# A change to a kernel

A Trainium2 kernel in Tile. Each change is traced through the code before it is run; then its result is given, and at the end why.

## The inputs

From the reference program:

~~~python
D_MODEL = 1024
BATCH = 1
SEQ = 512
DEPTH = 2
SB_HEADS = 4
SB_DIM = 64
DIFF_HEADS = 4
DIFF_QK_DIM = 64
DIFF_V_DIM = 2 * DIFF_QK_DIM
MLA_HEADS = 4
MLA_NOPE = 64
MLA_ROPE = 32
MLA_V = 64
MLA_Q_RANK = 256
MLA_KV_RANK = 128
MIX_WIDTH = SB_HEADS * SB_DIM + DIFF_HEADS * DIFF_V_DIM + MLA_HEADS * MLA_V
W_IN_SPLITS = (
    SB_HEADS * SB_DIM,
    SB_HEADS * SB_DIM,
    SB_HEADS * SB_DIM,
    DIFF_HEADS * 2 * DIFF_QK_DIM,
    DIFF_HEADS * 2 * DIFF_QK_DIM,
    DIFF_HEADS * DIFF_V_DIM,
    MLA_Q_RANK,
    MLA_KV_RANK,
    MLA_ROPE,
)
W_IN_COLS = sum(W_IN_SPLITS)
D_FF = 2816
PLE_DIM = 256
ROPE_THETA = 500000.0
PARTIAL_ROT = DIFF_QK_DIM // 4
Q_BLOCK = 128
EPS = 1e-6
kernel_name = 'hybrid_sb_diff_mla_macaron_trunk'
_drawn_inputs = setup_inputs
def setup_inputs(seed: int = 0) -> dict:
    key = jax.random.key(seed)
    ks = jax.random.split(key, 32)
    f32 = jnp.float32
    def w(k, shape, fan_in):
        return jax.random.normal(k, shape, f32) * (fan_in ** -0.5)
    def gain(k, shape):
        return 1.0 + 0.02 * jax.random.normal(k, shape, f32)
    L, D = DEPTH, D_MODEL
    return {
        'x': jax.random.normal(ks[0], (BATCH, SEQ, D), f32),
        'p': jax.random.normal(ks[1], (DEPTH, BATCH, SEQ, PLE_DIM), f32),
        'positions': jnp.broadcast_to(jnp.arange(SEQ, dtype=jnp.int32), (BATCH, SEQ)),
        'norm_ffn1': gain(ks[2], (L, D)),
        'w_ffn1_gu': w(ks[3], (L, D, 2 * D_FF), D),
        'w_ffn1_down': w(ks[4], (L, D_FF, D), D_FF),
        'norm_mix': gain(ks[5], (L, D)),
        'w_in': w(ks[6], (L, D, W_IN_COLS), D),
        'mla_q_norm': gain(ks[7], (L, MLA_Q_RANK)),
        'mla_w_uq': w(ks[8], (L, MLA_Q_RANK, MLA_HEADS * (MLA_NOPE + MLA_ROPE)), MLA_Q_RANK),
        'mla_kv_norm': gain(ks[9], (L, MLA_KV_RANK)),
        'mla_w_ukv': w(ks[10], (L, MLA_KV_RANK, MLA_HEADS * (MLA_NOPE + MLA_V)), MLA_KV_RANK),
        'diff_lambda_q1': 0.1 * jax.random.normal(ks[11], (L, DIFF_QK_DIM), f32),
        'diff_lambda_k1': 0.1 * jax.random.normal(ks[12], (L, DIFF_QK_DIM), f32),
        'diff_lambda_q2': 0.1 * jax.random.normal(ks[13], (L, DIFF_QK_DIM), f32),
        'diff_lambda_k2': 0.1 * jax.random.normal(ks[14], (L, DIFF_QK_DIM), f32),
        'diff_subln': gain(ks[15], (L, DIFF_V_DIM)),
        'w_out': w(ks[16], (L, MIX_WIDTH, D), MIX_WIDTH),
        'norm_ffn2': gain(ks[17], (L, D)),
        'w_ffn2_gu': w(ks[18], (L, D, 2 * D_FF), D),
        'w_ffn2_down': w(ks[19], (L, D_FF, D), D_FF),
        'norm_ple': gain(ks[20], (L, D)),
        'w_ple_gate': w(ks[21], (L, D, D), D),
        'w_ple_proj': w(ks[22], (L, PLE_DIM, D), PLE_DIM),
        'norm_final': gain(ks[23], (D,)),
    }
def setup_inputs(seed=0):
    import zlib
    import numpy as np
    out = dict(_drawn_inputs(seed))
    spreads = {}
    factors = {'norm_ffn1': 4.646,
     'mla_q_norm': 8.0,
     'mla_kv_norm': 8.0,
     'diff_subln': 15.041,
     'norm_ffn2': 6.753,
     'norm_ple': 64.0,
     'norm_final': 8.46}
    for name, (base, spread) in spreads.items():
        noise = np.random.default_rng([zlib.crc32(name.encode()), seed]).standard_normal(out[name].shape)
        drawn = base * np.exp(spread * noise) if base else spread * noise
        out[name] = __import__('jax').numpy.asarray(drawn.astype(out[name].dtype))
    for name, factor in factors.items():
        out[name] = (out[name] * factor).astype(out[name].dtype)
    return out
~~~

## The kernel

This version passes the check below. Parts that the changes do not touch are left out, as marked.

~~~python
import math
import numpy as np
import concourse.bass as bass
import concourse.bacc as bacc
import concourse.tile as tile
from concourse import mybir
from concourse.bass_utils import run_bass_kernel_spmd
F32 = mybir.dt.float32
F32R = mybir.dt.float32r
I32 = mybir.dt.int32
AF = mybir.ActivationFunctionType
ALU = mybir.AluOpType
AX = mybir.AxisListType
PSUM = bass.MemoryType.PSUM
P = 128
S = 512
D = 1024
KD = D // P
FF = 2816
NJ = FF // P
HALVES = ((0, 11), (11, 22))
DEPTH = 2
EPS = 1e-6
HALF_ROWS = (slice(0, S // 2), slice(S // 2, S))
NEG = -1.0e30
INV_D = [float.fromhex(v) for v in (
    '0x1.0000000000000p+0', '0x1.8d27600000000p-3', '0x1.3411900000000p-5', '0x1.ddee9e0000000p-8',
    '0x1.72ba420000000p-10', '0x1.1f91f00000000p-12', '0x1.be21880000000p-15', '0x1.5a0f4e0000000p-17')]
INV_M = [float.fromhex(v) for v in (
# ... lines 30 to 33 left out
ORDER = ('sb', 'df', 'sv', 'lat', 'dv', 'heads', 'o0', 'o2', 'pp', 'o6')
KINDS = ('sb', 'df', 'ml')
def _chunk_plan():
    plan = []
    def ffn(n):
        for lo, hi in HALVES:
            for j in range(lo, hi):
                plan.append((('g', n, j), KD * P))
                plan.append((('v', n, j), KD * P))
            for m in range(KD):
                plan.append((('dn', n, lo, m, 0), 6 * P))
                plan.append((('dn', n, lo, m, 1), 5 * P))
    ffn(1)
    def out(k0, k1):
        step = 8 // (k1 - k0)
        return [(('out', k0, k1, m, m + step), 1024) for m in range(0, KD, step)]
# ... lines 50 to 65 left out
PLAN = _chunk_plan()
WCOLS = sum(c for _, c in PLAN)
def _layer_weights(z, l):
    def kt(w):
        return w.reshape(-1, P, w.shape[1]).transpose(1, 0, 2)
# ... lines 71 to 82 left out
    sv = np.concatenate([win[:, :, 512:768], win[:, :, 2688:2720]], axis=2)
    parts = []
    for key, cols in PLAN:
        t = key[0]
# ... lines 87 to 108 left out
        else:
            w = pg[:, :, key[1] * P:(key[1] + 1) * P]
        parts.append(np.ascontiguousarray(w).reshape(-1))
        assert parts[-1].size == P * cols, key
    return np.concatenate(parts)
GAINS = (('norm_ffn1', 8), ('norm_mix', 8), ('norm_ffn2', 8), ('norm_ple', 8),
         ('mla_q_norm', 2), ('mla_kv_norm', 1), ('diff_subln', 1))
GCOL = {}
# ... lines 117 to 122 left out
NG = _c + 8
# ... lines 124 to 150 left out
def _pieces(v, n):
    out = []
    for i in range(n):
        if i == n - 1:
            out.append(float(np.float32(v)))
        else:
            e = math.floor(math.log2(abs(v))) - 11
            p = math.floor(v / 2.0 ** e) * 2.0 ** e
            out.append(p)
            v -= p
    return out
class Clock:
    def __init__(self):
        self.now = {'PE': 0.0, 'DVE': 0.0, 'ACT': 0.0, 'DMA': 0.0}
        self.written, self.used, self.free = {}, {}, {}
    @staticmethod
    def name(ap):
        return ap.tensor.name
    def ready(self, ap, engine=None):
        t, by = self.written.get(self.name(ap), (0.0, engine))
        return t + (0.0 if by == engine else 0.2 if by == 'PE' else 0.13)
    def start(self, engine, outs, ins):
        return max([self.now[engine]] + [self.ready(a, engine) for a in ins]
                   + [self.free.get(self.name(a), 0.0) for a in outs])
    def run(self, engine, cost, outs, ins, after=0.0):
        end = self.start(engine, outs, ins) + cost
        self.now[engine] = end
        for a in outs:
            self.written[self.name(a)] = (max(end + after, self.written.get(self.name(a), (0.0,))[0]), engine)
        for a in outs + ins:
            self.used[self.name(a)] = max(end + after, self.used.get(self.name(a), 0.0))
class Meter:
    def __init__(self, eng, clock, name):
        self.eng, self.clock, self.name = eng, clock, name
    def __getattr__(self, method):
        f = getattr(self.eng, method)
        def call(*args, **kw):
            r = f(*args, **kw)
            aps = [(k, v) for k, v in list(enumerate(args)) + list(kw.items()) if hasattr(v, 'tensor')]
            outs = [v for k, v in aps if k in (0, 'out', 'accum_out')]
            ins = [v for k, v in aps if k not in (0, 'out', 'accum_out')]
            self.clock.run(self.name, self.cost(method, outs, ins, args), outs, ins)
            return r
        return call
    def cost(self, method, outs, ins, args):
        n = 1
        for d in outs[0].shape[1:]:
            n *= d
        if self.name == 'PE':
            if method == 'transpose':
                return 0.84e-3 * n
            return 0.42e-3 * n * (4 if ins[-1].dtype == F32 else 1)
        if self.name == 'ACT':
            return 0.06 + 0.84e-3 * n + (0.09 if len(ins) > 1 else 0.0)
        fast = method in ('tensor_scalar', 'tensor_copy') and ins[0].space != PSUM
        return 0.07 + (0.53e-3 if fast else 1.04e-3) * n
class Engines:
    def __init__(self, nc):
        self.clock = Clock()
        self.vector = Meter(nc.vector, self.clock, 'DVE')
        self.scalar = Meter(nc.scalar, self.clock, 'ACT')
        self.tensor = Meter(nc.tensor, self.clock, 'PE')
        self.gpsimd, self.sync = nc.gpsimd, nc.sync
class Norm:
    def __init__(self, body, name, l, operands=True):
        self.b, self.name, self.l, self.operands = body, name, l, operands
        self.x, self.ss, self.last = [], None, None
    def take(self, k):
        if self.operands:
            self.operand(k)
        self.square(k)
    def operand(self, k):
        b = self.b
        if k % 4 == 0:
            self.xh, self.xl = b.quad(name='xh'), b.quad(name='xl')
        xh, xl = self.xh[:, k % 4], self.xl[:, k % 4]
        b.split(xh, xl, b.res[k], b.gain(self.name, self.l, k))
        self.x.append((xh, xl))
    def square(self, k, cols=slice(None)):
        b = self.b
        if self.operands or k < KD - 1:
            sq = b.t2(name='sq')[:, cols]
            b.nc.scalar.activation(sq, b.res[k][:, cols], AF.Square)
        if k == 0:
            self.ss = sq
        elif not self.operands and k == KD - 1:
            self.last = b.t2(name='sql') if self.last is None else self.last
            b.nc.scalar.activation(self.last[:, cols], b.res[k][:, cols], AF.Square)
        else:
            ss = self.ss[:, cols]
            b.nc.vector.tensor_tensor(out=ss, in0=ss, in1=sq, op=ALU.add)
    def rstd(self):
        if self.ss is None:
            for k in range(KD):
                self.square(k)
        return self.b.rsqrt(self.b.colsum([self.ss]), D)
SETS = {AF.Silu: 'silu_and_others', AF.Sin: 'silu_and_others', AF.Sigmoid: 'sigmoid_and_others',
        AF.Exp: 'natural_log_exp_and_others', AF.Ln: 'natural_log_exp_and_others'}
BIAS = 0.5
WINDOW = 4
BANKS = {'bank': 4, 'bank2': 4}
class Body:
    def __init__(self, tc, ctx, a, out, depth=DEPTH):
        self.tc, self.nc, self.a, self.out, self.depth = tc, Engines(tc.nc), a, out, depth
        self.bare = tc.nc
        pool = lambda name, bufs, **kw: ctx.enter_context(tc.tile_pool(name=name, bufs=bufs, **kw))
# ... lines 257 to 278 left out
    def t2(self, shape=(P, S), dt=F32, name='t2'):
        return self.temps.tile(list(shape), dt, name=name, tag='t2')
    def quad(self, shape=(P, 4, S), dt=F32R, name='q8'):
        return self.quads.tile(list(shape), dt, name=name, tag='q8')
    def sm(self, w=1, name='sm'):
        return self.small.tile([P, w], F32, name=name, tag='sm')
    def act(self, out, in_, func, **kw):
        order = mybir.DependencyInfo(mybir.DependencyClass.NoSync, mybir.DependencyReason.DATA)
        if self.act_set != SETS[func]:
            self.act_set = SETS[func]
            self.act_load = self.bare.scalar.preload_act_table_set(self.act_set)
            self.nc.clock.now['ACT'] += 1.28
            for u in self.act_users:
                self.tc.add_manual_dep(self.act_load.ins, u.ins.name, order, reason='tables')
            self.act_users = []
        i = self.nc.scalar.activation(out, in_, func, **kw)
        self.tc.add_manual_dep(i.ins, self.act_load.ins.name, order, reason='tables')
        self.act_users = self.act_users[-23:] + [i]
    def slot(self, kind):
        used = self.nc.clock.used
        return min((used.get(n, 0.0), i) for i, n in enumerate(self.slots[kind]) if n not in self.held[kind])
    def bank(self, name='bank', kind='bank', hold=False):
        ps = (self.ps if kind == 'bank' else self.ps2).tile([P, S], F32, name=name, tag=kind)
        t, i = self.slot(kind)
        self.slots[kind][i] = ps.tensor.name
        self.nc.clock.free[ps.tensor.name] = t + 0.13
        if hold:
            self.held[kind].add(ps.tensor.name)
        return ps
    def bank2(self, name='bank', hold=False):
        return self.bank(name, 'bank2', hold)
    def done(self, ps):
        for held in self.held.values():
            held.discard(ps.tensor.name)
    @staticmethod
    def at_once(steps):
        while True:
            try:
                next(steps)
            except StopIteration as e:
                return e.value
    def room(self, kind):
        while len(self.held[kind]) >= BANKS[kind]:
            yield 'blocked'
        yield from self.after(self.slot(kind)[0] + 0.13)
    def when(self, *aps):
        yield from self.after(max(self.nc.clock.ready(a) for a in aps))
    def after(self, t):
        if self.nc.clock.now['PE'] < t:
            yield t
    def either(self, name='bank'):
        self.any_bank = (self.any_bank + 1) % 8
        return self.bank(name) if (self.any_bank + 1) * BANKS['bank'] // 8 > self.any_bank * BANKS['bank'] // 8 \
            else self.bank2(name)
    def lighter(self, out, in_):
        c = self.nc.clock
        t = {e: c.start(e, [out], [in_]) + m.cost('tensor_copy', [out], [in_], ())
             for e, m in (('ACT', self.nc.scalar), ('DVE', self.nc.vector))}
        t['DVE'] += BIAS
        return min(t, key=t.get)
    def copy(self, out, in_, scale=None):
        nc = self.nc
        if self.lighter(out, in_) == 'ACT':
            if scale is None:
                nc.scalar.copy(out=out, in_=in_)
            else:
                nc.scalar.activation(out, in_, AF.Copy, scale=scale)
        elif scale is None:
            nc.vector.tensor_copy(out, in_)
        else:
            nc.vector.tensor_scalar(out, in_, scale, None, op0=ALU.mult)
    def st2(self, dt=F32, name='st'):
        return self.stage.tile([P, S], dt, name=name, tag='st')
    def move(self, out, in_, queue=None):
        as_f32 = lambda a: a.bitcast(F32) if a.dtype == F32R else a
        (queue or self.nc.sync).dma_start(out=as_f32(out), in_=as_f32(in_))
        self.nc.clock.run('DMA', 0.5, [out], [in_], 4.6)
    def fetch(self, i):
        l, key, cols = self.chunks[i]
        raw = self.wp.tile([P, cols], F32, name='raw', tag='raw')
        o = self.offs[i]
        self.nc.sync.dma_start(out=raw, in_=self.a['wts'][l, o:o + P * cols].rearrange('(p c) -> p c', p=P))
        self.fetched[i] = raw
    def split_to(self, i):
        while self.next_load <= i:
            n = self.next_load
            while self.next_fetch <= min(n + 1, len(self.chunks) - 1):
                self.fetch(self.next_fetch)
                self.next_fetch += 1
            hi = self.wp.tile([P, self.chunks[n][2]], F32R, name='whi', tag='whi')
            lo = self.wp.tile([P, self.chunks[n][2]], F32R, name='wlo', tag='wlo')
            self.split(hi, lo, self.fetched.pop(n))
            self.loaded[n] = (hi, lo)
            self.next_load += 1
    def weights(self, l, key, ahead=2):
        i = self.next_use
        last = len(self.chunks) - 1
        assert self.chunks[i][:2] == (l, key), (self.chunks[i], l, key)
        self.split_to(min(i + ahead, last))
        self.next_use += 1
        return self.loaded.pop(i)
    def mm3(self, ps, wh, wl, xh, xl, start, stop):
        mm = self.nc.tensor.matmul
        mm(ps, wh, xh, start=start, stop=False)
        mm(ps, wh, xl, start=False, stop=False)
        mm(ps, wl, xh, start=False, stop=stop)
    def split(self, hi, lo, src, scale=None):
        nc = self.nc
        self.copy(hi, src, scale)
        if scale is None:
            nc.vector.tensor_tensor(out=lo, in0=src, in1=hi.bitcast(F32), op=ALU.subtract)
        else:
            nc.vector.scalar_tensor_tensor(lo, src, scale, hi.bitcast(F32), op0=ALU.mult, op1=ALU.subtract)
    def colsum(self, tiles, kind='bank'):
        ps = self.bank('sum', kind, hold=True)
        for i, t in enumerate(tiles):
            self.nc.tensor.matmul(ps, self.ones, t, start=i == 0, stop=i == len(tiles) - 1)
        return ps
    def rsqrt_steps(self, ps, n, y=None, t=None):
        nc = self.nc
        y = self.t2(name='ry') if y is None else y
        t = self.t2(name='rt') if t is None else t
        self.act(y, ps, AF.Ln, scale=1.0 / n, bias=self.eps)
        self.act(y, y, AF.Exp, scale=-0.5)
        nc.scalar.activation(t, y, AF.Square)
        yield from self.when(t)
        nc.vector.scalar_tensor_tensor(t, ps, n * EPS, t, op0=ALU.add, op1=ALU.mult)
        nc.vector.tensor_scalar(t, t, -0.5 / n, 1.5, op0=ALU.mult, op1=ALU.add)
        nc.vector.tensor_tensor(out=t, in0=y, in1=t, op=ALU.mult)
        self.done(ps)
        return t
    def rsqrt(self, ps, n):
        return self.at_once(self.rsqrt_steps(ps, n))
    def gain(self, name, l, k):
        c = GCOL[name, l] + k
        return self.gains[:, c:c + 1]
    def setup(self):
        nc, a = self.nc, self.a
        self.gains = self.const.tile([P, NG], F32, name='gains')
# ... lines 418 to 420 left out
        self.res = [self.const.tile([P, S], F32, name=f'res{k}') for k in range(KD)]
# ... lines 422 to 426 left out
        cst = self.cst = self.const.tile([P, 8 + P + P + S + 4 * P], F32, name='cst')
# ... lines 428 to 432 left out
        self.eps = self.const.tile([P, 1], F32, name='eps')
        nc.vector.memset(self.eps, EPS)
        self.ones = self.const.tile([P, P], F32, name='ones')
        nc.vector.memset(self.ones, 1.0)
    def setup_late(self):
# ... lines 438 to 444 left out
        for c in (0, 4):
            s, co = self.sincos(pos, self.cc[:, c:c + 1])
            st = self.const.tile([P, S], F32, name=f'sin{c}')
            nc.vector.tensor_scalar(st, s, self.cc[:, c + 1:c + 2], None, op0=ALU.mult)
            ct = self.const.tile([P, S], F32, name=f'cos{c}')
# ... lines 450 to 452 left out
        lam = self.const.tile([P, self.depth], F32, name='lam')
# ... lines 454 to 459 left out
        dot = self.sm(DEPTH * 2, name='ldot')
        nc.vector.tensor_reduce(out=dot, in_=pr.rearrange('p l f d -> p (l f) d'), axis=AX.X, op=ALU.add)
        self.act(dot, dot, AF.Exp)
        self.sub_gain = self.const.tile([P, self.depth], F32, name='sub_gain')
        for l in range(self.depth):
            li = 0.8 - 0.6 * math.exp(-0.3 * l)
            nc.vector.tensor_tensor(out=lam[:, l:l + 1], in0=dot[:, 2 * l:2 * l + 1],
                                    in1=dot[:, 2 * l + 1:2 * l + 2], op=ALU.subtract)
            nc.vector.tensor_scalar(lam[:, l:l + 1], lam[:, l:l + 1], li, None, op0=ALU.add)
            nc.vector.tensor_scalar(self.sub_gain[:, l:l + 1], self.gain('diff_subln', l, 0), 1.0 - li, None,
                                    op0=ALU.mult)
        self.lam = lam
    def sincos(self, pos, inv):
# ... lines 473 to 477 left out
        first = True
        for scale in (2.0 ** 11, 1.0):
            pc = _pieces(2.0 * math.pi * scale, 4)
            v.tensor_scalar(n, r, 1.0 / (2.0 * math.pi * scale), magic, op0=ALU.mult, op1=ALU.add)
            v.tensor_scalar(n, n, -magic, None, op0=ALU.add)
            for i, c in enumerate(pc):
                if i < 2:
                    v.scalar_tensor_tensor(r, n, -c, r, op0=ALU.mult, op1=ALU.add)
                elif first:
                    v.tensor_scalar(lo, n, -c, None, op0=ALU.mult)
                    first = False
                else:
                    v.scalar_tensor_tensor(lo, n, -c, lo, op0=ALU.mult, op1=ALU.add)
        v.tensor_tensor(out=r, in0=r, in1=lo, op=ALU.add)
        lim = 3.1415925
        v.tensor_scalar(r, r, -lim, lim, op0=ALU.max, op1=ALU.min)
        s, c = self.t2(name='sin'), self.t2(name='cos')
        self.act(s, r, AF.Sin)
        nc.scalar.activation(t, r, AF.Abs)
        v.tensor_scalar(t, t, -1.0, math.pi / 2.0, op0=ALU.mult, op1=ALU.add)
        self.act(c, t, AF.Sin)
        return s, c
    def ffn(self, l, n, norm, nxt, hook=None):
        nc = self.nc
        x, r = norm.x, None
        for half, (lo, hi) in enumerate(HALVES):
# ... lines 504 to 508 left out
            for j in range(lo, hi):
# ... lines 510 to 520 left out
                nc.vector.tensor_tensor(out=g, in0=banks[0], in1=r, op=ALU.mult)
                self.act(s, g, AF.Silu)
                nc.vector.tensor_tensor(out=v, in0=banks[1], in1=r, op=ALU.mult)
                nc.vector.tensor_tensor(out=v, in0=v, in1=s, op=ALU.mult)
# ... lines 525 to 527 left out
            for m in range(KD):
                ps = self.either('dn')
                k = 0
                for part in range(2):
                    wh, wl = self.weights(l, ('dn', n, lo, m, part))
                    for i in range(6 - part):
                        c = slice(i * P, (i + 1) * P)
                        self.mm3(ps, wh[:, c], wl[:, c], hid[k][0], hid[k][1], k == 0, k == 10)
                        k += 1
                nc.vector.scalar_tensor_tensor(self.res[m], ps, 0.5, self.res[m], op0=ALU.mult, op1=ALU.add)
                if half == 1:
                    nxt.take(m)
    def proj_t(self, l, key, x, box):
        yield from self.room('bank')
        wh, wl = self.weights(l, key)
        yield from self.when(wh, wl)
        ps = self.bank('pt')
        for k in range(KD):
            c = slice(k * P, (k + 1) * P)
            self.mm3(ps, wh[:, c], wl[:, c], x[k][0], x[k][1], k == 0, k == KD - 1)
            if k % 2:
                yield 'go'
        box.append(ps)
# ... lines 551 to 568 left out
                        yield 'go'
        return banks
    def stack_q(self, st, kind, q, h0):
        qh, ql = self.t2(dt=F32R, name='qh'), self.t2(dt=F32R, name='ql')
        self.split(qh, ql, q)
        def move():
            yield from self.when(qh, ql)
            for h in range(2):
                rows = slice(64 * h, 64 * h + 64)
                t = self.t2(dt=F32R, name='qs')
                self.move(t[0:64], qh[rows])
                self.move(t[64:128], ql[rows])
                st['q', kind, h0 + h] = t
        self.spawn(move())
    def stack_k(self, st, kind, k, h0):
        parts = self.t2(dt=F32R, name='kh'), self.t2(dt=F32R, name='kl')
        self.split(parts[0], parts[1], k)
        def move():
            yield from self.when(*parts)
            for h in range(2):
                rows = slice(64 * h, 64 * h + 64)
                dup = []
                for p in parts:
                    t = self.t2(dt=F32R, name='kdup')
                    self.move(t[0:64], p[rows])
                    self.move(t[64:128], p[rows])
                    dup.append(t)
                st['k', kind, h0 + h] = dup
        self.spawn(move())
    def scores(self, st, kind, h, qt):
        while ('q', kind, h) not in st or ('k', kind, h) not in st:
            yield 'blocked'
        qs, (khh, kll) = st['q', kind, h], st['k', kind, h]
        yield from self.when(qs, khh, kll)
        yield from self.room('bank2')
        ps = self.bank2('sc', hold=True)
        q0 = qt * P
        o = ps[:, 0:S - q0]
        self.nc.tensor.matmul(o, qs[:, q0:q0 + P], khh[:, q0:], start=True, stop=False)
        self.nc.tensor.matmul(o, qs[:, q0:q0 + P], kll[:, q0:], start=False, stop=True)
        return o
    def transposed(self, at, qt, a):
        nb = 4 - qt
        yield from self.when(a)
        yield from self.room('bank2')
        ps = self.bank2('tr')
        for b in range(nb):
            self.nc.tensor.transpose(ps[:, b * P:(b + 1) * P], a[:, b * P:(b + 1) * P], self.ident)
        src = ps[:, 0:nb * P].rearrange('p (b q) -> p b q', b=nb)
        sl = (slice(None), slice(qt, 4), slice(qt * P, (qt + 1) * P))
        self.copy(at[sl], src)
    def weighted(self, ps, at, v):
        for kt in (3, 2, 1, 0):
            n = (kt + 1) * P
            self.nc.tensor.matmul(ps[:, 0:n], v(kt), at[:, kt, 0:n], start=kt == 3, stop=kt == 0)
    def rotate(self, ps, tabs, apart, c=None):
        nc = self.nc
        sw = self.t2(name='rs')
        c = self.t2(name='rc') if c is None else c
        for g in range(0, P, apart):
            o = g ^ apart
            nc.scalar.copy(out=sw[g:g + apart], in_=ps[o:o + apart])
        nc.vector.tensor_tensor(out=c, in0=ps, in1=tabs[0], op=ALU.mult)
        nc.vector.tensor_tensor(out=sw, in0=sw, in1=tabs[1], op=ALU.mult)
        nc.vector.tensor_tensor(out=c, in0=c, in1=sw, op=ALU.add)
        return c
    def masked(self, ps, n, scale):
        z, nm = self.st2(name='e')[:, 0:n], self.sm(name='nm')
        self.nc.vector.tensor_tensor_reduce(out=z, in0=ps, in1=self.m_incl[:, 0:n], scale=-scale, scalar=3.0e38,
                                            op0=ALU.add, op1=ALU.min, accum_out=nm)
        self.done(ps)
        return z, nm
    def latents(self, l, x, st):
        nc = self.nc
        cq, sums = [], []
        for c in range(3):
            box = []
            yield from self.proj_t(l, ('in', 2304 + c * P), x, box)
            t = self.t2(name='lat')
            nc.vector.tensor_tensor(out=t, in0=box[0], in1=st['r'], op=ALU.mult)
            cq.append(t)
            sq = self.t2(name='sq')
            nc.scalar.activation(sq, t, AF.Square)
            sums.append(sq)
        def norms():
            yield from self.when(*sums)
            yield from self.room('bank2')
            rq = yield from self.rsqrt_steps(self.colsum(sums[0:2], 'bank2'), 256)
            yield from self.room('bank2')
            rk = yield from self.rsqrt_steps(self.colsum(sums[2:3], 'bank2'), 128)
            cn = []
            for c in range(3):
                t = cq[c]
                nc.vector.tensor_tensor(out=t, in0=t, in1=(rq, rk)[c // 2], op=ALU.mult)
                ch, cl = self.t2(dt=F32R, name='ch'), self.t2(dt=F32R, name='cl')
                g = self.gain('mla_q_norm', l, c) if c < 2 else self.gain('mla_kv_norm', l, 0)
                self.split(ch, cl, t, g)
                cn.append((ch, cl))
                yield 'go'
            st['cn'] = cn
        self.spawn(norms(), st['scores'])
    def latent_heads(self, l, st):
        nc = self.nc
        while 'cn' not in st:
            yield 'blocked'
        cn = st['cn']
        yield from self.when(*(t for c in cn for t in c))
        wq, wk = self.weights(l, ('uq',)), self.weights(l, ('ukv',))
        lq, lk = self.quad(dt=F32, name='latq'), self.quad((P, 2, S), F32, name='latk')
        yield from self.when(*wq, *wk)
        yield from self.room('bank')
        ps = self.bank('kpe')
        for t in range(4):
            nc.tensor.transpose(ps[:, t * P:(t + 1) * P], st['pe'][:, t], self.ident)
        self.rotate(ps, self.rope_m, 32, lq[:, 3])
        yield 'go'
        for m in (2, 0, 1):
            yield from self.room('bank')
            ps = self.bank('uq')
            for k in range(2):
                c = slice(k * 384 + m * P, k * 384 + (m + 1) * P)
                self.mm3(ps, wq[0][:, c], wq[1][:, c], cn[k][0], cn[k][1], k == 0, k == 1)
            if m == 2:
                self.rotate(ps, self.rope_m, 32, lq[:, m])
            else:
                self.copy(lq[:, m], ps)
            yield 'go'
        for m in range(2):
            yield from self.room('bank')
            ps = self.bank('uk')
            c = slice(m * P, (m + 1) * P)
            self.mm3(ps, wk[0][:, c], wk[1][:, c], cn[2][0], cn[2][1], True, True)
            self.copy(lk[:, m], ps)
            yield 'go'
        st['vm'] = self.quad((P, 4, 256), F32, name='vm')
        for t in range(4):
            yield from self.room('bank')
            ps = self.bank('uv')
            ts = slice(t * P, (t + 1) * P)
            mm = nc.tensor.matmul
            mm(ps[:, 0:256], cn[2][0][:, ts], wk[0][:, 256:512], start=True, stop=False)
            mm(ps[:, 0:256], cn[2][0][:, ts], wk[1][:, 256:512], start=False, stop=False)
            mm(ps[:, 0:256], cn[2][1][:, ts], wk[0][:, 256:512], start=False, stop=True)
            self.copy(st['vm'][:, t], ps[:, 0:256])
            yield 'go'
        st['lat'] = lq, lk
    def latent_ops(self, h, lat):
        lq, lk = lat
        pair, odd = h // 2, h % 2
        rows = slice(64 * odd, 64 * odd + 64)
        a, b = (slice(0, 64), slice(64, P))
        q, k = self.t2(name='qlat'), self.t2(name='klat')
        self.move(q[a], lq[rows, pair])
        self.move(q[b], lq[64 * pair:64 * pair + 64, 2])
        self.move(k[a], lk[rows, pair])
        self.move(k[b], lq[rows, 3])
        return q, k
    def diff_qk(self, l, x, st):
        st['scratch'] = s = self.dram.tile([2, 2, 64, 8, S], F32, name='scratch', tag='scratch')
        for m in range(4):
            for i, c in enumerate((768, 1280)):
                box = []
                yield from self.proj_t(l, ('in', c + m * P), x, box)
                hi, lo = self.t2(dt=F32R, name='dh'), self.t2(dt=F32R, name='dl')
                if m == 0:
                    t = self.rotate(box[0], st['rope'], 64)
                else:
                    t = self.t2(name='dp')
                    self.nc.vector.tensor_tensor(out=t, in0=box[0], in1=st['r'], op=ALU.mult)
                self.split(hi, lo, t)
                self.spawn(self.store(s, m, i, (hi, lo), st))
    def store(self, s, m, i, parts, st):
        yield from self.when(*parts)
        for p, t in enumerate(parts):
            self.move(s[i, p, 16 * m:16 * m + 16].rearrange('d c t -> (d c) t'), t)
        st['stored'] = st.get('stored', 0) + 1
    def diff_ops(self, st, h):
        s, hc = st['scratch'], slice(2 * h, 2 * h + 2)
        a, b = slice(0, 64), slice(64, P)
        q, kh, kl = (self.pairs.tile([P, 2, S], F32R, name='dops', tag='pr') for _ in range(3))
        self.move(q, s[0, :, :, hc].rearrange('p d c t -> (p d) c t'), self.nc.gpsimd)
        for t, half, p in ((kh, a, 0), (kh, b, 0), (kl, a, 1), (kl, b, 1)):
            self.move(t[half], s[1, p, :, hc], self.nc.gpsimd)
        for c in range(2):
            st['q', 'df', 2 * h + c], st['k', 'df', 2 * h + c] = q[:, c], (kh[:, c], kl[:, c])
    def out_proj(self, l, k0, k1, mixed, nxt=None):
        step = 8 // (k1 - k0)
        for m0 in range(0, KD, step):
            wh, wl = self.weights(l, ('out', k0, k1, m0, m0 + step))
            for m in range(m0, m0 + step):
                yield from self.room('bank')
                ps = self.bank('wo')
                for k in range(k0, k1):
                    yield from self.when(wh, wl, *mixed[k])
                    o = ((k - k0) * step + m - m0) * P
                    c = slice(o, o + P)
                    self.mm3(ps, wh[:, c], wl[:, c], mixed[k][0], mixed[k][1], k == k0, k == k1 - 1)
                    yield 'go'
                self.nc.vector.tensor_tensor(out=self.res[m], in0=ps, in1=self.res[m], op=ALU.add)
                if nxt:
                    nxt.take(m)
    def ple_proj(self, l, st):
        pin = []
        for k in range(2):
            t = self.t2(name='pin')
            self.nc.gpsimd.dma_start(out=t, in_=self.a['pT'][l, k * P:(k + 1) * P, :])
            ph, pl = self.t2(dt=F32R, name='ph'), self.t2(dt=F32R, name='pl')
            self.split(ph, pl, t)
            pin.append((ph, pl))
        st['ple'] = []
        for m0 in range(0, KD, 4):
            wh, wl = self.weights(l, ('pp', m0, m0 + 4))
            for m in range(4):
                yield from self.room('bank')
                yield from self.when(wh, wl, *pin[0], *pin[1])
                ps = self.bank('pp')
                for k in range(2):
                    c = slice((k * 4 + m) * P, (k * 4 + m + 1) * P)
                    self.mm3(ps, wh[:, c], wl[:, c], pin[k][0], pin[k][1], k == 0, k == 1)
                t = self.t2(name='ppj')
                self.copy(t, ps)
                st['ple'].append(t)
                yield 'go'
    def sb_stage(self, st, h, qt):
        nc = self.nc
        n = S - qt * P
        z = yield from self.scores(st, 'sb', h, qt)
        nc.vector.tensor_tensor(out=z[:, 0:P], in0=z[:, 0:P], in1=self.m_strict, op=ALU.add)
        run, beta = self.st2(name='run')[:, 0:n], self.st2(name='beta')[:, 0:n]
        self.act(run, z, AF.Sigmoid, scale=-0.125)
        self.act(beta, z, AF.Sigmoid, scale=0.125)
        self.done(z)
        yield from self.when(run)
        nc.vector.tensor_tensor_scan(run, run, run, 1.0, ALU.mult, ALU.min)
        yield from self.when(beta)
        nc.vector.tensor_tensor(out=beta[:, 1:n], in0=beta[:, 1:n], in1=run[:, 0:n - 1], op=ALU.mult)
        st['weights', 'sb', h, qt] = beta
    def diff_stage(self, st, l, h, qt):
        nc = self.nc
        n = S - qt * P
        z = []
        for c in range(2):
            ps = yield from self.scores(st, 'df', 2 * h + c, qt)
            z.append(self.masked(ps, n, 0.125))
        sm, r = self.sm(2, name='sum'), self.sm(2, name='rec')
        for c, (e, nm) in enumerate(z):
            yield from self.when(e, nm)
            self.act(e, e, AF.Exp, scale=-1.0, bias=nm, accum_out=sm[:, c:c + 1])
        (e0, _), (e1, _) = z
        yield from self.when(sm)
        nc.vector.reciprocal(r, sm)
        nc.vector.tensor_tensor(out=r[:, 1:2], in0=r[:, 1:2], in1=self.lam[:, l:l + 1], op=ALU.mult)
        yield from self.when(r)
        self.copy(e1, e1, r[:, 1:2])
        yield from self.when(e1)
        nc.vector.scalar_tensor_tensor(e0, e0, r[:, 0:1], e1, op0=ALU.mult, op1=ALU.subtract)
        st['weights', 'df', h, qt] = e0
    def mla_stage(self, st, h, qt):
        nc = self.nc
        q0 = qt * P
        n = S - q0
        q, k = st['ops', h]
        yield from self.when(q, k)
        yield from self.room('bank2')
        ps = self.bank2('msc', hold=True)[:, 0:n]
        nc.tensor.matmul(ps, q[:, q0:q0 + P], k[:, q0:], start=True, stop=True)
        e, nm = self.masked(ps, n, 96.0 ** -0.5)
        yield from self.when(e, nm)
        sm, r = self.sm(name='sum'), self.sm(name='rec')
        self.act(e, e, AF.Exp, scale=-1.0, bias=nm, accum_out=sm)
        yield from self.when(sm)
        nc.vector.reciprocal(r, sm)
        yield from self.when(r)
        self.copy(e, e, r)
        st['weights', 'ml', h, qt] = e
    def join_heads(self, st, h, ats, v, tile0):
        while v not in st:
            yield 'blocked'
        yield from self.when(*ats, st[v])
        yield from self.room('bank2')
        ps = self.bank2('av', hold=True)
        for kt in (3, 2, 1, 0):
            n = (kt + 1) * P
            for i, at in enumerate(ats):
                self.nc.tensor.matmul(ps[64 * i:64 * i + 64, 0:n], st[v][:, kt, 64 * (h + i):64 * (h + i) + 64],
                                      at[:, kt, 0:n], start=kt == 3, stop=kt == 0)
        mh, ml = self.t2(dt=F32R, name='mh'), self.t2(dt=F32R, name='ml')
        self.split(mh, ml, ps)
        self.done(ps)
        st['mixed'][tile0 + h // 2] = (mh, ml)
    def diff_finish(self, st, h, at):
        while 'dv' not in st:
            yield 'blocked'
        yield from self.when(at, st['dv'])
        yield from self.room('bank2')
        ps = self.bank2('dav')
        self.weighted(ps, at, lambda kt: st['dv'][:, kt, h * P:(h + 1) * P])
        o, sq = self.t2(name='do'), self.t2(name='dsq')
        self.copy(o, ps)
        yield from self.when(o)
        self.nc.scalar.activation(sq, o, AF.Square)
        st['do'].append((o, sq))
    def diff_norm(self, st, l):
        nc = self.nc
        while len(st['do']) < 4:
            yield 'blocked'
        yield from self.when(*(sq for _, sq in st['do']))
        yield from self.room('bank2')
        ps = self.bank2('dss', hold=True)
        for h in range(4):
            nc.tensor.matmul(ps[32 * h:32 * h + 32], self.ones[:, 0:32], st['do'][h][1], start=True, stop=True)
        rr = yield from self.rsqrt_steps(ps, P)
        yield from self.when(rr)
        banks = {}
        for h in range(4):
            o = st['do'][h][0]
            for i in (h, h + 1) if h % 2 == 0 else ():
                yield from self.room('bank2')
                banks[i] = self.bank2('drr')
            for i in (h, h + 1) if h % 2 == 0 else ():
                r = slice(32 * i, 32 * i + 32)
                nc.tensor.matmul(banks[i], self.spread[r, i], rr[r], start=True, stop=True)
            nc.vector.tensor_tensor(out=o, in0=o, in1=banks[h], op=ALU.mult)
            mh, ml = self.t2(dt=F32R, name='mh'), self.t2(dt=F32R, name='ml')
            self.split(mh, ml, o, self.sub_gain[:, l:l + 1])
            st['mixed'][2 + h] = (mh, ml)
            yield 'go'
    def until(self, gen, mark):
        for y in gen:
            if y == mark:
                return
            yield y
    def spawn(self, thread, before=None):
        self.threads.insert(self.threads.index(before) if before else 0, thread)
    def weave(self, threads):
        self.threads, now, wait, idle = threads, self.nc.clock.now, {}, 0
        while threads:
            for t in threads:
                if wait.get(t, 0.0) > now['PE']:
                    continue
                y = next(t, 'end')
                if y == 'end':
                    threads.remove(t)
                elif y == 'blocked':
                    continue
                elif y != 'go':
                    wait[t] = y
                    if y > now['PE']:
                        continue
                idle = 0
                break
            else:
                idle += 1
                times = [wait[t] for t in threads if wait.get(t, 0.0) > now['PE']]
                assert times or idle < 3, 'no thread can go on'
                if times and idle > 1:
                    now['PE'], idle = min(times), 0
    def mixing(self, l, norm, nxt):
        nc = self.nc
        st = {'mixed': {}, 'do': []}
        x = norm.x
        def start():
            r = None
            for c in range(4):
                box = []
                yield from self.proj_t(l, ('in', c * P), x, box)
                if r is None:
                    r = st['r'] = norm.rstd()
                t = self.t2(name='sbqk')
                nc.vector.tensor_tensor(out=t, in0=box[0], in1=r, op=ALU.mult)
                (self.stack_q, self.stack_k)[c // 2](st, 'sb', t, 2 * (c % 2))
            st['rope'] = []
            for tab in self.rope_d:
                t = self.t2(name='rot')
                nc.vector.tensor_tensor(out=t, in0=tab, in1=r, op=ALU.mult)
                st['rope'].append(t)
            yield from self.room('bank')
            ps = self.bank('rt')
            for t in range(4):
                nc.tensor.transpose(ps[:, t * P:(t + 1) * P], r[:, t * P:(t + 1) * P], self.ident)
            rt = st['rt'] = self.sm(4, name='rt')
            nc.vector.tensor_copy(rt, ps.rearrange('p (t c) -> p t c', t=4)[:, :, 0])
        def sb_v():
            rt = st['rt']
            vs = self.quad((P, 4, 256), F32, name='vs')
            pe = st['pe'] = self.temps.tile([P, 4, P], F32, name='pe', tag='t2')
            nc.gpsimd.memset(pe, 0.0)
            banks = yield from self.proj_n(l, [('sv', 0, 3), ('sv', 3, 6), ('sv', 6, 8)], x, 288)
            for t in range(4):
                self.copy(vs[:, t], banks[t][:, 0:256], rt[:, t:t + 1])
                src = banks[t][:, 256:288].rearrange('p (x i) -> p x i', x=2)
                for odd in range(2):
                    half = pe[:, t, 64 * odd:64 * odd + 64].rearrange('p (x o i) -> p x o i', x=2, o=2)
                    self.copy(half[:, :, odd], src, rt[:, t:t + 1])
                self.done(banks[t])
            st['vs'] = vs
        def diff_v():
            dv = self.quad(dt=F32, name='dv')
            banks = yield from self.proj_n(l, [('dv', k, k + 2) for k in range(0, KD, 2)], x, 512)
            for t in range(4):
                self.copy(dv[:, t], banks[t], st['rt'][:, t:t + 1])
                self.done(banks[t])
            st['dv'] = dv
        stages = [(kind, h, qt) for kind in KINDS for h in range(4) for qt in (3, 2, 1, 0)]
        under_way = []
        def scores():
            for kind, h, qt in stages:
                while len(under_way) >= WINDOW:
                    yield 'blocked'
                if kind == 'sb':
                    stage = self.sb_stage(st, h, qt)
                elif kind == 'df':
                    while st.get('stored') != 8:
                        yield 'blocked'
                    if h == 0 and qt == 3:
                        self.diff_ops(st, 0)
                    elif h < 3 and qt == 1:
                        self.diff_ops(st, h + 1)
                    stage = self.diff_stage(st, l, h, qt)
                else:
                    while 'lat' not in st:
                        yield 'blocked'
                    for i in range(min(h + 2, 4) if qt == 3 else 0):
                        if ('ops', i) not in st:
                            st['ops', i] = self.latent_ops(i, st['lat'])
                    stage = self.mla_stage(st, h, qt)
                under_way.append((kind, h, qt))
                self.spawn(stage, scores)
                yield 'go'
        def values():
            for kind, h, qt in stages:
                while ('weights', kind, h, qt) not in st:
                    yield 'blocked'
                if qt == 3:
                    at = self.quad(dt=F32, name='at')
                yield from self.transposed(at, qt, st.pop(('weights', kind, h, qt)))
                under_way.pop(0)
                yield 'go'
                if qt == 0:
                    if kind == 'df':
                        finish = self.diff_finish(st, h, at)
                    elif h % 2 == 0:
                        even = at
                        continue
                    else:
                        finish = self.join_heads(st, h - 1, (even, at), 'vs' if kind == 'sb' else 'vm',
                                                 0 if kind == 'sb' else 6)
                    self.spawn(finish, values)
                    yield 'go'
        def out(k0, k1):
            while any(k not in st['mixed'] for k in range(k0, k1)):
                yield 'blocked'
            yield from self.out_proj(l, k0, k1, st['mixed'], nxt if ORDER[-1] == f'o{k0}' else None)
        steps = {
            'sb': start, 'sv': sb_v, 'dv': diff_v,
            'lat': lambda: self.latents(l, x, st), 'heads': lambda: self.latent_heads(l, st),
            'df': lambda: self.diff_qk(l, x, st), 'pp': lambda: self.ple_proj(l, st),
            'o0': lambda: out(0, 2), 'o6': lambda: out(6, 8), 'o2': lambda: out(2, 6),
        }
        def fill():
            for step in ORDER:
                yield from steps[step]()
        values, scores = values(), scores()
        st['scores'] = scores
        self.weave([values, self.diff_norm(st, l), scores, fill()])
        return st['ple']
    def ple(self, l, proj, norm, nxt):
        nc = self.nc
        x, r = norm.x, None
        for m in range(KD):
            wh, wl = self.weights(l, ('pg', m))
            ps = self.either('pg')
            for k in range(KD):
                c = slice(k * P, (k + 1) * P)
                self.mm3(ps, wh[:, c], wl[:, c], x[k][0], x[k][1], k == 0, k == KD - 1)
            if r is None:
                r = norm.rstd()
            parts = (slice(0, S),) if m < KD - 1 or nxt.operands else HALF_ROWS
            t = self.t2(name='gate')
            for c in parts:
                nc.vector.tensor_tensor(out=t[:, c], in0=ps[:, c], in1=r[:, c], op=ALU.mult)
                self.act(t[:, c], t[:, c], AF.Sigmoid)
            for c in parts:
                nc.vector.tensor_tensor(out=t[:, c], in0=t[:, c], in1=proj[m][:, c], op=ALU.mult)
                nc.vector.tensor_tensor(out=self.res[m][:, c], in0=t[:, c], in1=self.res[m][:, c], op=ALU.add)
                if len(parts) > 1:
                    nxt.square(m, c)
            if len(parts) == 1:
                nxt.take(m)
    def final(self, norm):
        nc = self.nc
        steps = []
        y, r = self.t2(name='ry'), self.t2(name='rt')
        for c in HALF_ROWS:
            ps = self.bank('sum')[:, c]
            nc.tensor.matmul(ps, self.ones, norm.ss[:, c], start=True, stop=False)
            nc.tensor.matmul(ps, self.ones, norm.last[:, c], start=False, stop=True)
            steps.append(self.rsqrt_steps(ps, D, y[:, c], r[:, c]))
        while steps:
            steps = [s for s in steps if next(s, None) is not None]
        for k in range(KD):
            t = self.t2(name='fin')
            nc.vector.scalar_tensor_tensor(t, self.res[k], self.gain('norm_final', 0, k), r, op0=ALU.mult,
                                           op1=ALU.mult)
            nc.sync.dma_start(out=self.out[k * P:(k + 1) * P, :], in_=t)
    def run(self):
        norm = lambda name, l, **kw: Norm(self, name, l, **kw)
        self.setup()
        n1 = norm('norm_ffn1', 0)
        self.split_to(0)
        for k in range(KD):
            n1.operand(k)
        for l in range(self.depth):
            nm, n2, npl = (norm(n, l) for n in ('norm_mix', 'norm_ffn2', 'norm_ple'))
            self.ffn(l, 1, n1, nm, hook=self.setup_late if l == 0 else None)
            proj = self.mixing(l, nm, n2)
            self.ffn(l, 2, n2, npl)
            n1 = norm('norm_ffn1', l + 1) if l + 1 < self.depth else norm('norm_final', 0, operands=False)
            self.ple(l, proj, npl, n1)
        self.final(n1)
def body(tc, a, out, depth=DEPTH):
    from contextlib import ExitStack
    with ExitStack() as ctx:
        Body(tc, ctx, a, out, depth).run()
def kernel(**inputs):
    z = {k: np.asarray(v) for k, v in inputs.items()}
    arrays = _layout(z)
    nc = bacc.Bacc('TRN2', target_bir_lowering=False, num_devices=1)
    aps = {k: nc.dram_tensor(f'in_{k}', v.shape, mybir.dt.from_np(v.dtype), kind='ExternalInput').ap()
           for k, v in arrays.items()}
    out = nc.dram_tensor('out', (D, S), F32, kind='ExternalOutput').ap()
    with tile.TileContext(nc) as tc:
        body(tc, aps, out)
    r = run_bass_kernel_spmd(nc, [{f'in_{k}': v for k, v in arrays.items()}], core_ids=[0])
    return np.ascontiguousarray(r.results[0]['out'].T[::-1])[None]
~~~

## The check

Each version is built for the chip and then run in the instruction-level simulator with its race detector on. The run must end, and the outputs must be finite and agree with the reference within bounds. A version can fail by a data race, a semaphore race, a deadlock, NaN or inf, wrong values, a read of memory that it has not written, or a refusal by the build. The simulator fills memory that was never written with NaN and refuses most reads of bytes that still belong to an earlier tile. Tile gives a tile its slot at its first write; tiles of one tag take their slots in the order in which the code first writes them, while other ready work may be reordered; a deadlock over slots is found when the kernel is built.

## Change 1, to the kernel above

~~~diff
--- before.py
+++ after.py
@@ -1047,9 +1047,17 @@
             t = self.t2(name='gate')
             for c in parts:
                 nc.vector.tensor_tensor(out=t[:, c], in0=ps[:, c], in1=r[:, c], op=ALU.mult)
-                self.act(t[:, c], t[:, c], AF.Sigmoid)
+                if len(parts) == 1:
+                    self.act(t[:, c], t[:, c], AF.Sigmoid)
+                else:
+                    self.act(t[:, c], t[:, c], AF.Exp, scale=-1.0)
             for c in parts:
-                nc.vector.tensor_tensor(out=t[:, c], in0=t[:, c], in1=proj[m][:, c], op=ALU.mult)
+                if len(parts) == 1:
+                    nc.vector.tensor_tensor(out=t[:, c], in0=t[:, c], in1=proj[m][:, c], op=ALU.mult)
+                else:
+                    nc.vector.tensor_scalar(t[:, c], t[:, c], 1.0, None, op0=ALU.add)
+                    nc.vector.reciprocal(t[:, c], t[:, c])
+                    nc.vector.tensor_tensor(out=t[:, c], in0=t[:, c], in1=proj[m][:, c], op=ALU.mult)
                 nc.vector.tensor_tensor(out=self.res[m][:, c], in0=t[:, c], in1=self.res[m][:, c], op=ALU.add)
                 if len(parts) > 1:
                     nxt.square(m, c)
~~~

### Trace

1. The diff has one region, in `ple`.
- First hunk line: in the `parts` loop, a one-part tile keeps `AF.Sigmoid`. A two-part tile gets `self.act(t[:, c], t[:, c], AF.Exp, scale=-1.0)` in place on the `gate` tile (tag `t2`, [128, 512] F32).
- Second: in the following loop, a two-part tile gets `tensor_scalar` add 1.0, `reciprocal`, then the old multiply by `proj[m][:, c]`, all in place.
- No new tile, bank, explicit semaphore, DMA or index appears.

2. Which trips take the new branch? `parts = (slice(0, S),) if m < KD - 1 or nxt.operands else HALF_ROWS`.
- Layer 0: `nxt` is `norm('norm_ffn1', 1)` with operands true, so all eight m have one part.
- Layer 1: `nxt` is `norm('norm_final', 0, operands=False)`. For m = 0 and m = 3 there is one part; for m = 7 there are two, columns 0:256 and 256:512.
- So the new path runs once, over 128 x 512 values.

3. Who writes the bytes that Exp reads? `tensor_tensor(out=t[:, c], in0=ps[:, c], in1=r[:, c], op=ALU.mult)` writes the same c just before. The vector chain then reads t[:, c], written by Exp. `tensor_scalar` fully writes what `reciprocal` reads, and `reciprocal` what the multiply reads. Every byte is written under that name first. Closed.

4. Are the new in-place steps ordered? Three VectorE instructions stand back to back on t. The Trainium skill's VectorE page warns that the DRAIN does not make a same-engine read-after-write safe without a semaphore. Here the dependencies are recorded by Tile from each instruction's accesses to t and the waits are generated; no critical section switches that off. The half slices are disjoint, so the two halves need no mutual order. Operands fully coincide, so the partial-overlap trouble of the two-port mode does not arise. Closed.

5. Is the table set right? `SETS` maps Exp to `natural_log_exp_and_others`. At m = 6 `act_set` is `silu_and_others`; at m = 7 part 0 the set changes, one `preload_act_table_set` is issued, and it is tied behind each entry of `act_users` by `add_manual_dep`. Part 1 finds the set unchanged. The Square calls in `nxt.square` go outside `act`, as they already did between loads of either set. In `final`, `self.act(y, ps, AF.Ln, ...)` finds the set already active. The dependencies point from later to earlier instructions, so no cycle forms.

6. Are operands legal? t is SBUF F32, Exp has immediate scale, `reciprocal` is a VectorE instruction with SBUF operands, and 1.0 is an immediate. `Meter.call` takes argument 0 as output and argument 1 as input, and 1.0 has no `tensor` attribute. PSUM is read only by the unchanged multiply. No space growth. Closed.

7. Is the arithmetic equal? 1 / (1 + exp(-g)) is sigmoid(g) in exact arithmetic, and 1 + exp(-g) is at least 1, so no division by zero. The question is the range of exp(-g) in fp32, whose exp overflows above about 88.7.
- `factors` sets `'norm_ple': 64.0`, on gains near 1, so the gain is about 64.
- `Norm.operand` folds it in: `b.split(xh, xl, b.res[k], b.gain(self.name, self.l, k))`. Multiplying by r normalises the row to unit RMS, so the input of the product has RMS about 64.
- `w_ple_gate` is drawn with `fan_in ** -0.5` for D = 1024, so g has standard deviation about 64 * sqrt(1024) / 32 = 64.
- g < -88.7 is beyond 1.39 deviations, roughly 8 percent. Of 65536 values, about 5400 overflow; the extreme, near 4 deviations, is exp(256).

8. What follows from overflow? Neither Exp call has a clamp before it, and no max or min follows the multiply by r. Exp writes +inf into t; `tensor_scalar` gives inf + 1 = inf; `reciprocal` gives 0; 0 times a finite `proj` is 0, which is also the sigmoid's limit. The result would be finite and right if inf were tolerated. But inf does turn up on the way in t. Elsewhere the printed code keeps such places finite: `masked` clamps with `scalar=3.0e38` and `ALU.min`, and Exp there gets the row extreme as bias.

9. Left-out lines in `rsqrt_steps` and `__init__` do not touch this value.

10. Weighing: ordering, tables, operands and initialisation close. The certain event is +inf from `AF.Exp` at layer 1, m = 7, on thousands of elements, on any schedule. It fails the version only if inf counts as a failure in an intermediate, which the check's wording may include. The remaining doubt is whether an inf that collapses to 0 gets reported. Forecast: inf on the way.

Verdict before the run: it produces NaN or inf (chance of passing: 24 in 100).

### Result

The version produced NaN or inf.

~~~text
NonfiniteError: dt.float32@gate_15417_set:[[512, 128], [1, 256]]_acted has 2915 nonfinite elements, 8.8958740234375%
~~~

## Trying a fix

Steps 7 and 8 found this fault: the unclamped `AF.Exp` writes +inf. The message's `gate` tile, stride 512, is one half, `[1, 256]`, at m = 7 of layer 1; its 2915 nonfinite elements of 128 x 256 are 8.896 percent, near step 7's 8 percent. Clamping g from below cures it.

~~~diff
--- before.py
+++ after.py
@@ -1051,4 +1051,5 @@
                     self.act(t[:, c], t[:, c], AF.Sigmoid)
                 else:
+                    nc.vector.tensor_scalar(t[:, c], t[:, c], -80.0, None, op0=ALU.max)
                     self.act(t[:, c], t[:, c], AF.Exp, scale=-1.0)
             for c in parts:
~~~

With g at least -80, Exp gives at most about 5.5e34, and the reciprocal at least about 1.8e-35, a normal fp32 number. Clamped gates differ from the true sigmoid by under 2e-35, far below any bound. Large positive g only underflows to 0 and yields 1. The clamp adds two in-place VectorE instructions, ordered by Tile, and no tile or bank. A value fault hidden behind the stop, or a table-order fault, is the small remaining risk. Chance of passing: 94 in 100.

The patched version passed the check.

The run confirms that a floor of -80 under g keeps the check's values finite and within bounds; the patched version was not run on a chip. The patch cures the fault and keeps the change: the last gate is still computed by Exp, add and reciprocal. What it gives up is one more VectorE instruction per half and the exact value of g below -80. The printed code shows no other place to mend.

## Why change 1 failed

The rule comes from the message, whose name ends in `_acted`: a nonfinite element in the result of an activation counts as a failure, whatever later instructions make of it.

Before the change these lines were protected by `AF.Sigmoid`, whose output is bounded for any logit, so the wide spread of g could not bring an inf into the `gate` tile.

On a chip, inf + 1, then a reciprocal of 0, would give the right limit, if the VectorE reciprocal returns 0 for inf. That was not run, so harm there is unclear.

The trace in hindsight. Step 7 decided it, and its estimate of the tail fits the result.

Step 8 says "`masked` clamps with `scalar=3.0e38` and `ALU.min`". That value most likely only seeds the minimum written to `accum_out=nm`; what keeps that Exp finite is `bias=nm` with `scale=-1.0`, so its argument is at most about 0.

Step 5 says "At m = 6 `act_set` is `silu_and_others`", which is false: `SETS` maps Sigmoid to `sigmoid_and_others`, so that set is active at m = 6. The set still changes at m = 7, so the step's conclusion holds.

Step 9 is wrong that `rsqrt_steps` has left-out lines, since it is printed whole; for `__init__`, "do not touch this value" is a guess about unseen lines.

The result settles step 10's doubt: an inf that would later collapse to 0 is still reported. The failing run does not show whether its final output would have been right. The patched version passed with the same Exp, table switch, add and reciprocal in place, which bears out the conclusions of steps 4 to 6 and the identity in step 7.

To carry over. When a sigmoid is rewritten as 1 / (1 + exp(-g)), work out the spread of g from the input gains and compare it with fp32 exp's limit near 88.7, since this check rejects an inf in an intermediate even if a later reciprocal would send it to 0.
